# A change to a kernel

A Trainium2 kernel in raw Bass. Each change is traced through the code before it is run; then its result is given, and at the end why.

## The inputs

From the reference program:

~~~python
D_MODEL = 1024
BATCH = 1
SEQ = 512
DEPTH = 2
GRID_W = 64
CTX_LEN = 256
CHUNK = 64
GLA_HEADS = 4
GLA_DK = 64
GLA_DV = 128
GLA_GATE_RANK = 16
GLA_GATE_TAU = 16.0
ATT_Q_HEADS = 8
ATT_KV_HEADS = 2
ATT_HEAD_DIM = 64
ATT_GROUP = ATT_Q_HEADS // ATT_KV_HEADS
ROPE_AXIS_DIM = ATT_HEAD_DIM // 2
ROPE_THETA = 10000.0
Q_BLOCK = 128
HGRN_HEADS = 8
HGRN_DF = 128
HGRN_DV = D_MODEL // HGRN_HEADS
D_FF = ((8 * D_MODEL + 3 * 256 - 1) // (3 * 256)) * 256
EVEN_SIZES = (GLA_HEADS * GLA_DK, GLA_HEADS * GLA_DK, GLA_HEADS * GLA_DV, GLA_HEADS * GLA_DV, 2 * GLA_GATE_RANK,
              ATT_Q_HEADS * ATT_HEAD_DIM, ATT_KV_HEADS * ATT_HEAD_DIM, ATT_KV_HEADS * ATT_HEAD_DIM)
ODD_SIZES = (HGRN_HEADS * HGRN_DF,) * 3 + (HGRN_HEADS * HGRN_DV,) * 2
EVEN_MIX = GLA_HEADS * GLA_DV + ATT_Q_HEADS * ATT_HEAD_DIM
ODD_MIX = HGRN_HEADS * HGRN_DV
DEPTH_2 = 1
N_BRANCHES = 2
EPS = 1e-6
F32 = jnp.float32
DN_HEADS = 8
DN_DK = 128
DN_DV = 128
DN_CONV = 5
DN_CHUNK = 64
def setup_inputs(seed=0):
    out = dict(first_inputs(seed))
    for name, value in second_inputs(seed + 1).items():
        if name != "x":
            out[name + "_2"] = value
    return out
def setup_inputs(seed=0):
    import zlib
    import numpy as np
    out = dict(_drawn_inputs(seed))
    spreads = {}
    factors = {'norm_post_mix': 2.925,
     'norm_pre_ffn': 2.74,
     'norm_post_ffn': 3.254,
     'gla_b_gate': 5.496,
     'gla_out_norm': 4.129,
     'att_q_norm': 8.0,
     'att_k_norm': 8.0,
     'hgrn_lower_bounds': 8.0,
     'hgrn_out_norm': 4.314,
     'ctx_2': 3.491,
     'ada_b_2': 3.054,
     'norm1_g_2': 7.563,
     'norm2_g_2': 4.283,
     'dn_norm_g_2': 8.0,
     'q_a_norm_g_2': 8.0,
     'kv_a_norm_g_2': 8.0,
     'q_norm_g_2': 8.0,
     'k_norm_g_2': 8.0}
    for name, (base, spread) in spreads.items():
        noise = np.random.default_rng([zlib.crc32(name.encode()), seed]).standard_normal(out[name].shape)
        drawn = base * np.exp(spread * noise) if base else spread * noise
        out[name] = jnp.asarray(drawn.astype(out[name].dtype))
    for name, factor in factors.items():
        out[name] = (out[name] * factor).astype(out[name].dtype)
    return out
~~~

## The kernel

This version passes the check below. Parts that the changes do not touch are left out, as marked.

~~~python
import contextlib
import concourse.bass as bass
from concourse import mybir
F32 = mybir.dt.float32
U32 = mybir.dt.uint32
ALU = mybir.AluOpType
ACT = mybir.ActivationFunctionType
AX = mybir.AxisListType
P = 128
D = 1024
KD = D // P
CTX, LAT = 256, 512
N_TOK = CTX + LAT
TILES = N_TOK // P
CTX_TILES = CTX // P
DFF = 2816
# ... lines 17 to 32 left out
    first = 0
# ... lines 34 to 39 left out
    def __init__(self, room, sem, src):
        n, width = src.shape[1], src.shape[2]
        self.tile = room[:, 0:n * width].rearrange("p (k n) -> p k n", k=n)
        self.sem, self.src, self.loads = sem, src, 1
# ... lines 44 to 46 left out
    def __init__(self, room, sem, srcs):
        n, self.width = srcs[0].shape[1], srcs[0].shape[2]
        self.tile = room[:, 0:n * self.width * len(srcs)].rearrange("p (k n) -> p k n", k=n)
        self.sem, self.srcs, self.loads = sem, srcs, len(srcs)
# ... lines 51 to 54 left out
    def __init__(self, eng, sem):
        self.eng, self.sem, self.n = eng, sem, 0
# ... lines 57 to 70 left out
MOD_GROUPS = 4
MOD_PART = 512 // MOD_GROUPS
MOD_ROWS = [slice(P // MOD_GROUPS * g, P // MOD_GROUPS * g + 2) for g in range(MOD_GROUPS)]
# ... lines 74 to 76 left out
class Modulation:
    def __init__(self, sc, row, w, bias, mod, b0, b1):
        self.sc, self.row, self.b0, self.b1 = sc, row, b0, b1
        self.w = w.rearrange("(p k) n -> p k n", p=P)
        self.bias = bias.rearrange("(a b g c) -> g a b c", a=1, b=12, g=MOD_GROUPS)
        self.mod = mod.rearrange("r (b g c) -> g r b c", b=12, g=MOD_GROUPS)
# ... lines 83 to 88 left out
    half = KD // 2
# ... lines 90 to 99 left out
        def sb(name, *shape):
            return stack.enter_context(nc.sbuf_tensor(f"{tag}_{name}", [P, *shape], F32))
# ... lines 102 to 106 left out
        ps = stack.enter_context(nc.psum_tensor(f"{tag}_ps", [P, 8, 512], F32))
        block, S = stack.enter_context(phase(nc, tag, "z_in", "w_in*4", "z_mm", "z_taken", "s1_done", "s2_done", "s3_done", "s4_done", "t1_done", "t2_done", "t3_done", "t4_done", "product",
                                             "p1_taken", "p2_taken", "p3_taken", "p4_taken", "p5_taken", "p6_taken", "p7_taken", "c22_done", "finished", "stored*2", also=[ahead.sem]))
# ... lines 110 to 258 left out
    blocks = mod.b1 - mod.b0
    with contextlib.ExitStack() as stack:
        def sb(name, *shape):
            return stack.enter_context(nc.sbuf_tensor(f"{tag}_{name}", [P, *shape], F32))
        c = sb("c", n, KD)
        e = sb("e", n, KD)
        ident = sb("ident", P)
        wt = sb("w", blocks, KD, 512)
        ot = sb("mod", blocks, MOD_PART)
# ... lines 268 to 271 left out
        ps = stack.enter_context(nc.psum_tensor(f"{tag}_ps", [P, 8, 512], F32))
        block, S = stack.enter_context(phase(nc, tag, "cond_in", "ident_in", f"x_in*{TILES}", f"w_in*{blocks - 1}", "last_in*4", "bias_in", "gain_in", "tables_in", "cond_exp", "cond_own", "cond_done",
                                             "squared", "mean_done", "root_done", "r_done", "xn_done", "turned_a", "turned_d", "taken_a", "taken_d",
                                             "mod_mm", "mod_out", "stored", "cols_in", "mul_done", "hT_a", "hT_d"))
# ... lines 276 to 381 left out
                nc.vector.scalar_tensor_tensor(mul[:, row, :], cols[:, 1 + row, :], 1.0, cols[:, 0, :], ALU.add, ALU.mult).then_inc(S["mul_done"], 1)
# ... lines 383 to 389 left out
    def __init__(self, w, tables, sem, srcs, first):
        E = EXPERTS
        lat = TILES - CTX_TILES
        self.tile = first[:, 0:KD * E].rearrange("p (k e) -> p k e", k=KD)
        at = KD * E
        self.exps = first[:, at:at + lat * E].rearrange("p (m e) -> p m e", m=lat)
        at += lat * E
        self.red = first[:, at:at + 3 * lat].rearrange("p (j m) -> p j m", j=3)
        self.pairs, self.at = [(self.tile, w)], {}
        at = 0
        for name, src, width in srcs:
            self.at[name] = tables[:, at:at + width]
            self.pairs.append((self.at[name], src))
            at += width
        self.sem, self.loads = sem, len(self.pairs)
# ... lines 405 to 407 left out
def closing(nc, tag, xT, kt, jobs, x, y, hT, ident, gate, norm, tile0=0, width=512, ring=3, readout=None, ahead=None, then=None, router=None):
# ... lines 409 to 412 left out
    n_tiles, blocks = len(tiles), len(jobs)
    BANKS = 6
    TURNS = [(BANKS, BANKS + 1)] * (n_tiles - 1) + [(0, 1)]
    rows_used = range(2) if tile0 == 0 else range(1)
    def row_of(t):
        return 1 if t < CTX_TILES else 0
    with contextlib.ExitStack() as stack:
        def sb(name, *shape):
            return stack.enter_context(nc.sbuf_tensor(f"{tag}_{name}", [P, *shape], F32))
# ... lines 422 to 437 left out
        ps = stack.enter_context(nc.psum_tensor(f"{tag}_ps", [P, 8, 512], F32))
        block, S = stack.enter_context(phase(nc, tag, f"w_in*{2 * ring}", "first_in*3", "gates_in", "cols_in", "gate_done", "mul_done", "mm_done", "squared", "yg_done", "mean_done", "root_done",
                                             "r1_done", "x_done", "x_squared", "x_mean", "x_root", "r2_done", "xn_done", "turned_a", "turned_d", "taken_a", "taken_d", "head_done",
                                             "o_squared", "o_sum", "o_mean", "o_root", "o_r", "o_scaled", "o_done", "o_turned", "o_taken_a", "o_taken_d",
                                             "logits", "top_done", "shifted", "exp_done", "exp_sum", "inverted", also=[ahead.sem] if ahead else ()))
# ... lines 443 to 453 left out
        def _(sp):
            def weights(j):
                v, c, wd, _ = jobs[j]
                for part, (k0, k1) in enumerate(halves):
                    for parts_, src in v[part] if type(v) is tuple else ((slice(0, P), v[:, k0:k1, :]),):
                        sp.dma_start(wt[parts_, j % ring, k0:k1, 0:wd], src[:, :, c:c + wd]).then_inc(S["w_in"][2 * (j % ring) + part], 16)
            v, c, wd, _ = jobs[0]
            for n, (k0, k1) in enumerate(firsts):
                part = k0 >= kt // 2
                at = halves[part][0] if type(v) is tuple else 0
                for parts_, src in v[part] if type(v) is tuple else ((slice(0, P), v),):
                    sp.dma_start(wt[parts_, 0, k0:k1, 0:wd], src[:, k0 - at:k1 - at, c:c + wd]).then_inc(S["first_in"][n], 16)
            for row in rows_used:
                sp.dma_start(gates[:, row, :], over_partitions(mod_g[row, gate_at * D:(gate_at + 1) * D])).then_inc(S["gates_in"], 16)
# ... lines 468 to 474 stand in the diff
# ... lines 475 to 615 left out
        def _(dve):
# ... lines 617 to 627 left out
            def take(t):
# ... lines 629 to 631 left out
                for k in range(4):
                    ins = nc.vector.tensor_scalar(hT[:, 4 + k, t * P:(t + 1) * P], ps[:, TURNS[n][1], k * P:(k + 1) * P], mul[:, row, 4 + k:5 + k], cols[:, 3 + row, 4 + k:5 + k], ALU.mult, ALU.add)
                ins.then_inc(S["taken_d"], 1)
# ... lines 635 to 653 left out
            if readout is not None:
                read_out(0)
                take_o(0)
# ... lines 657 to 666 stand in the diff
                    nc.vector.tensor_tensor(gates[:, row, :], gates[:, row, :], gain_sb, ALU.mult).then_inc(S["gate_done"], 1)
                dve.wait_ge(S["gate_done"], len(rows_used))
            for j, (v, c, wd, units) in enumerate(jobs):
                last = j == blocks - 1
                for i, (t, _) in enumerate(units):
                    u = j * n_tiles + i
                    if last and gain is not None:
# ... lines 674 to 681 left out
                    if j == blocks - 2 and gain is not None:
                        if blocks > 2:
                            nc.vector.tensor_reduce(head[:, t:t + 1], parts[:, t, 0:blocks - 1], AX.X, ALU.add).then_inc(S["r1_done"], 1)
# ... lines 685 to 690 left out
                    if gain is not None:
                        dve.wait_ge(S["root_done"], i + 1)
                        nc.vector.reciprocal(r1[:, 0, t:t + 1], r1[:, 1, t:t + 1]).then_inc(S["r1_done"], 1)
                        dve.wait_ge(S["r1_done"], (n_tiles if blocks > 2 else 0) + i + 1)
# ... lines 695 to 705 left out
            if router:
# ... lines 707 to 713 left out
                nc.vector.tensor_reduce(router.red[:, 1, :], router.exps, AX.X, ALU.add).then_inc(S["exp_sum"], 1)
# ... lines 715 to 721 stand in the diff
    half = KD // 2
    lo, hi = slice(0, half), slice(half, KD)
    blocks = w_gate.shape[1] // width
    n_units = 2 * blocks
    views = [w.rearrange("(p k) n -> p k n", p=P) for w in (w_gate, w_up)]
    n_mod = 0 if mod is None else mod.b1 - mod.b0
    after, left = [], n_mod
# ... lines 729 to 732 left out
    first, second = slice(tok0, tok0 + span), slice(tok0 + span, N_TOK)
# ... lines 734 to 736 left out
    BANKS = 6
    with contextlib.ExitStack() as stack:
        def sb(name, *shape):
            return stack.enter_context(nc.sbuf_tensor(f"{tag}_{name}", [P, *shape], F32))
        wt = [home.rearrange("p (k n) -> p k n", k=KD) for home in homes]
        sums = room[:, 0:2 * 4 * half * P].rearrange("p (n s k f) -> p n s k f", n=2, s=4, k=half)
# ... lines 743 to 747 left out
        new = [extra[:, q * span:(q + 1) * span] if q < n_first else more_new[:, q - n_first, :] for q in range(6)]
# ... lines 749 to 763 stand in the diff
            return wt[n % 4][:, cols, row * P:(row + 1) * P]
        def weights_here(eng, n):
            if n == 0:
                eng.wait_ge(front.sem, 16)
# ... lines 768 to 771 left out
        def number(n, p):
            return 7 * n + ORDER.index(p) + 1
        def result(n, p):
# ... lines 775 to 780 stand in the diff
                    sp.wait_ge(S["product"], 7 * 2 * (b - 1))
# ... lines 782 to 785 left out
                if n_mod and b == 1:
# ... lines 787 to 797 stand in the diff
                    for a in range(2):
# ... lines 799 to 804 stand in the diff
        def _(pe):
            def product(n, p, lhs, rhs):
                q = number(n, p) - 1
                if q >= BANKS:
                    before, i = divmod(q - BANKS, 7)
                    pe.wait_ge(taken[ORDER[i]], before + 1)
# ... lines 811 to 813 left out
            for n in range(n_units):
                b, up = divmod(n, 2)
                s = sums[:, n % 2, :, :, :]
# ... lines 817 to 822 stand in the diff
                pe.wait_ge(S["s2_done"], n + 1)
# ... lines 824 to 832 left out
                if up:
# ... lines 834 to 847 stand in the diff
                b, up = divmod(n, 2)
# ... lines 849 to 857 left out
        def _(pool):
# ... lines 859 to 869 left out
            for n in range(n_units):
                b, up = divmod(n, 2)
# ... lines 872 to 877 stand in the diff
                        nc.gpsimd.tensor_tensor(hid[:, 2 * b + f, cols], kept(n - 1, q), kept(n, q), ALU.mult).then_inc(S["hid_made"], 1)
        @block.vector
        def _(dve):
            def weight_sums(n):
                s = sums[:, n % 2, :, :, :]
                dve.wait_ge(S["s1_done"], n + 1)
# ... lines 884 to 892 stand in the diff
            weight_sums(0)
            dve.wait_ge(S["t2_done"], 1)
            nc.vector.tensor_tensor(t4[:, :, :], b21, t2[:, :, :], ALU.subtract).then_inc(S["t4_done"], 1)
            for n in range(n_units):
                b, up = divmod(n, 2)
# ... lines 898 to 912 left out
                if up:
                    for m in range(n_mod):
                        if after[m] != b:
                            continue
                        dve.wait_ge(S["mod_mm"], m + 1)
# ... lines 918 to 924 stand in the diff
    gain_n, mod_n, shift_at, scale_at = norm
    STEPS = DFF // P // 2
    half = D // 2
    tiles = list(range(tile0, TILES))
    n_pairs = len(tiles) // 2
    couples = [(tiles[p], tiles[p + n_pairs]) for p in range(n_pairs)]
    extra = list(range(CTX_TILES)) if before is not None else []
# ... lines 932 to 934 left out
    rows_used = range(2) if tile0 == 0 else range(1)
# ... lines 936 to 946 left out
    with contextlib.ExitStack() as stack:
        def sb(name, *shape):
            return stack.enter_context(nc.sbuf_tensor(f"{tag}_{name}", [P, *shape], F32))
        raw = [home.rearrange("p (r n) -> p r n", r=2) for home in raw]
# ... lines 951 to 954 left out
        tail = small[:, 7 * KD:]
# ... lines 956 to 959 left out
        ps = stack.enter_context(nc.psum_tensor(f"{tag}_ps", [P, 8, 512], F32))
        block, S = stack.enter_context(phase(nc, tag, f"w_in*{RAW}", "gates_in", "cols_in", "before_in", "gate_done", "mul_done",
                                             "t1_done", "t2_done", "t3_done", "t4_done", "s1_done", "s2_done", "s34_done", "step", "product",
                                             "p1_taken", "p2_taken", "p3_taken", "p4_taken", "p5_taken", "p6_taken", "p7_taken", "c22_done",
                                             "y_squared", "y_mean", "y_root", "y_r", "gated", "x_done", "x_squared", "x_mean", "x_root", "x_r", "xn_done",
                                             "turned_a", "turned_d", "taken_a", "taken_d", also=early_in))
# ... lines 966 to 1219 left out
                            nc.vector.scalar_tensor_tensor(mul[:, row, :], cols[:, 1 + row, :], 1.0, cols[:, 0, :], ALU.add, ALU.mult).then_inc(S["mul_done"], 1)
# ... lines 1221 to 1254 left out
UPTO = (1, 2)
# ... lines 1256 to 1258 left out
N_TABLES = 5 + 2 * LEVELS
# ... lines 1260 to 1270 left out
        half = 1 << level
# ... lines 1272 to 1286 left out
GLA_HEADS, GLA_DK, GLA_DV, GLA_RANK, GLA_TAU = 4, 64, 128, 16, 16.0
ATT_HEADS, ATT_KV, ATT_DH = 8, 2, 64
# ... lines 1289 to 1297 left out
def even_mixer(nc, tag, hT, w_in, w_gate, b_gate, o, og, second, raw, av, cst, ident, ahead):
    N, PAIRS, DK = N_TOK, GLA_HEADS // 2, GLA_DK
# ... lines 1300 to 1355 left out
        at, out = 0, {}
# ... lines 1357 to 1361 left out
    ring = 3
    with contextlib.ExitStack() as stack:
        def sb(name, *shape):
            return stack.enter_context(nc.sbuf_tensor(f"{tag}_{name}", [P, *shape], F32))
# ... lines 1366 to 1370 left out
        acc = sb("acc", 2, TILES, P)
        state = sb("state", 10, P)
        v = sb("v", TILES, GLA_HEADS * GLA_DV)
        bias = sb("bias", 2, PAIRS)
# ... lines 1375 to 1377 left out
        ps = stack.enter_context(nc.psum_tensor(f"{tag}_ps", [P, 8, 512], F32))
        block, S = stack.enter_context(phase(nc, tag, f"w_in*{ring}", "const_in", "cleared", "mm_done", "evac", "min_done", "log_done", "g_done",
                                             "a_ready", "k_ready", "k_mixed", "q_mixed", "k_scaled", "q_scaled", "t_done", "score", "placed",
                                             "turned", "kd_done", "ds_mm", "state_done", "out_mm", "o_done", also=[ahead.sem]))
# ... lines 1382 to 1639 left out
        def _(dve):
# ... lines 1641 to 1697 left out
            def carry(p, b):
# ... lines 1699 to 1705 left out
                for i in range(i0, i1):
                    for d in range(2):
                        n = 2 * i + d
                        ds = ps[:, update_bank[b], (n - 2 * i0) * P:(n - 2 * i0 + 1) * P]
                        if i == 0:
                            ins = nc.vector.tensor_copy(state[:, n, :], ds)
                        else:
                            c = turn_order[d][i]
                            dve.wait_ge(S["state_done"], 10 * p + n - 1)
                            ins = nc.vector.scalar_tensor_tensor(state[:, n, :], state[:, n - 2, :], total[:, d, c:c + 1], ds, ALU.mult, ALU.add)
# ... lines 1716 to 1741 left out
def even_attention(nc, tag, raw, av, hT, scan, scan_gain, q_gain, k_gain, I, ident, mods, tokens, then):
    DH, N = ATT_DH, N_TOK
# ... lines 1744 to 1746 left out
    PAIRS, KEY = ATT_HEADS // 2, ATT_HEADS // 2
    scale = DH ** -0.5
# ... lines 1749 to 1759 stand in the diff
        jobs_through[u] = len(jobs)
    jobs_of = {u: [n for n, job in enumerate(jobs) if job[0] == u] for u in range(len(units))}
    with contextlib.ExitStack() as stack:
        def sb(name, *shape):
            return stack.enter_context(nc.sbuf_tensor(f"{tag}_{name}", [P, *shape], F32))
# ... lines 1765 to 1782 left out
        n_mod = len(chunks)
        assert n_mod == OPENING + sum(len(mod_at(j)) for j in range(PAIRS))
        wm = sb("wm", 2, KD, 512)
        ot = sb("mod", n_mod, MOD_PART)
        ps = stack.enter_context(nc.psum_tensor(f"{tag}_ps", [P, 8, 512], F32))
        block, S = stack.enter_context(phase(nc, tag, "gain_in", "rope_in", "sel_in", "scan_gain_in", "marks_set", "ot_set", "squares", "ss_mm", "q_rows", "q_turned", "mean_done", "root_done", "rs_done", "rk_turned", "rk_copied", "rk_mm",
                                             "k_scaled", "gained", "swapped", "roped", "scores", "max_done", "exp_done", "normed", "b_normed", "turned",
                                             "taken", "pv_done", "stored", "inverted", "rotated", "top_done",
                                             "scan_sq", "scan_sq_act", "scan_sum", "scan_mean", "scan_root", "scan_r", "scan_scaled", "scan_done", "scan_turned", "scan_taken", "mod_in*2", "bias_in", "mod_mm", "mod_out", "mod_stored", "x_in", "half_bank"))
# ... lines 1792 to 1846 left out
        def _(pe):
            def modulate(m, bank=7):
                mod = chunks[m][0]
                pe.wait_ge(S["mod_in"][m % 2], 16 * (m // 2 + 1))
                if m >= len(OPENING_BANKS):
                    pe.wait_ge(S["mod_out"], m)
                for k in range(KD):
                    for g in range(MOD_GROUPS):
                        mm = nc.tensor.matmul(ps[MOD_ROWS[g], bank, 0:MOD_PART], mod.sc[:, mod.row:mod.row + 2, k], wm[:, m % 2, k, g * MOD_PART:(g + 1) * MOD_PART],
                                              start=k == 0, stop=k == KD - 1)
                mm.then_inc(S["mod_mm"], 1)
# ... lines 1858 to 1883 left out
            nc.tensor.matmul(ps[:, 5, :], swap[:, :], raw[:, KEY, CTX:], start=True, stop=True).then_inc(S["swapped"], 1)
# ... lines 1885 to 1889 left out
            def qk(u):
# ... lines 1891 to 1896 left out
                for n, (a, k0, k1) in enumerate(pieces):
                    rows = slice(a * DH, (a + 1) * DH)
                    if n == 3:
                        pe.wait_ge(S["half_bank"], LAT_UNITS * j + order.index(t) + 1)
                    mm = nc.tensor.matmul(scores_of(u, a, k0, k1), raw[rows, j, t * P:(t + 1) * P], raw[rows, KEY, k0:k1], start=True, stop=True)
# ... lines 1902 to 1905 left out
            def other_free(u):
# ... lines 1907 to 1914 stand in the diff
                j, t = units[u]
                n_keys = keys_of(t)
                m = jobs[n][1]
                if m == 0 and u == 0:
                    pe.wait_ge(S["mod_out"], len(OPENING_BANKS))
# ... lines 1920 to 1929 left out
                for i in range(4):
                    b, kt = divmod(4 * m + i, n_keys)
# ... lines 1932 to 1935 left out
            def values(j, lat):
                if j:
# ... lines 1938 to 1944 stand in the diff
                        rows = slice(a * DH, (a + 1) * DH)
                        src = (pT if lat else pTc)[:, (1 - a) * n_keys + kt, :]
                        mm = nc.tensor.matmul(ps[rows, OTHER, 0:LAT if lat else CTX], av[:, kt, rows], src, start=kt == 0, stop=kt == n_keys - 1)
# ... lines 1948 to 1959 left out
            for u, (j, t) in enumerate(units):
# ... lines 1961 to 1967 left out
                if t >= CTX_TILES:
# ... lines 1969 to 1975 stand in the diff
                    turn_scan(2 * j + at // 2)
                if at == 0 and j:
                    pe.wait_ge(S["stored"], 2 * j)
                if at == 3 and j + 1 < PAIRS:
                    pe.wait_ge(S["roped"], j + 3)
                if at == LAT_UNITS:
                    taken(u - 1)
                    values(j, True)
# ... lines 1984 to 1990 stand in the diff
            keep_busy(nc, ps[:, TURN, :].rearrange("p (a n) -> p a n", a=4), ident, ident.unsqueeze(1).broadcast_to([P, 4, P]), 4)
        @block.scalar
        def _(act):
            def square(n):
                if n >= 2:
                    act.wait_ge(S["ss_mm"], n - 1)
                nc.scalar.activation(sq[:, n % 2, :], raw[:, tiles[n], :], ACT.Square).then_inc(S["squares"], 1)
# ... lines 1998 to 2012 left out
            act.wait_ge(S["ss_mm"], 1 + PAIRS)
            for bank, t0, t1 in ((Q_ROWS[0], 0, CTX), (Q_ROWS[1], CTX, N)):
                nc.scalar.copy(q_rows[:, t0:t1], ps[0:2 * PAIRS, bank, 0:t1 - t0]).then_inc(S["q_rows"], 1)
# ... lines 2016 to 2059 left out
        def _(dve):
            def modulated(m, bank):
                dve.wait_ge(S["mod_mm"], m + 1)
                if m == 0:
                    dve.wait_ge(S["bias_in"], 16 * MOD_GROUPS * len(mods))
                nc.vector.tensor_tensor(ot[:, m, :], ps[:, bank, 0:MOD_PART], ot[:, m, :], ALU.add).then_inc(S["mod_out"], 1)
# ... lines 2066 to 2137 left out
            for u, (j, t) in enumerate(units):
# ... lines 2139 to 2149 left out
                if u == 0:
                    modulated(len(OPENING_BANKS), OTHER)
                if j + 1 < PAIRS and at == 3:
                    dve.wait_ge(S["gained"], j + 2)
                    rope(j + 1, OTHER, j + 3)
# ... lines 2155 to 2161 stand in the diff
def odd_mixer(nc, tag, hT, w_in, bounds, o, sets, spare, cst, ident, ahead, out_gain, gain):
    H, N = HGRN_HEADS, N_TOK
    F, B = 0, 1
    LATENT = TILES - CTX_TILES
# ... lines 2166 to 2184 left out
    def tokens(what, n, first):
# ... lines 2186 to 2211 left out
        at, out, total = 0, {}, sum(share)
# ... lines 2213 to 2217 left out
    ring = 3
    with contextlib.ExitStack() as stack:
        def sb(name, *shape):
            return stack.enter_context(nc.sbuf_tensor(f"{tag}_{name}", [P, *shape], F32))
# ... lines 2222 to 2229 left out
        acc = spare[:, 0:LAT].rearrange("p (c i) -> p c i", c=LATENT)
# ... lines 2231 to 2233 left out
        ps = stack.enter_context(nc.psum_tensor(f"{tag}_ps", [P, 8, 512], F32))
        block, S = stack.enter_context(phase(nc, tag, f"w_in*{ring}", "const_in", "top_done", "bounds_exp", "bounds_done", "mm_done", "evac", "q_done",
                                             "a_ready", "k_ready", "k_mixed", "q_mixed", "k_scaled", "q_scaled", "t_done", "score", "placed",
                                             "turned", "kd_done", "ds_mm", "state_done", "out_mm", "o_done", "own", "gain_in", "gate_done",
                                             "s1_done", "s2_done", "s3_done", "s4_done", "t1_done", "t2_done", "t3_done", "t4_done", "product",
                                             "p1_taken", "p2_taken", "p3_taken", "p4_taken", "p5_taken", "p6_taken", "p7_taken", "c22_done", also=[ahead.sem]))
# ... lines 2240 to 2528 left out
        def _(dve):
# ... lines 2530 to 2623 left out
            def carry(h, b):
# ... lines 2625 to 2631 left out
                for i in range(i0, i1):
                    for d in range(2):
# ... lines 2634 to 2637 left out
                        else:
                            c = turn_order[d][i]
                            dve.wait_ge(S["state_done"], 10 * h + n - 1)
                            ins = nc.vector.scalar_tensor_tensor(state[:, n, :], state[:, n - 2, :], total[:, d, c:c + 1], ds, ALU.mult, ALU.add)
# ... lines 2642 to 2682 left out
def even_block(nc, I, hT, mix, x, cst, ident, mods, tokens, ahead, then):
    with (
        nc.sbuf_tensor("even_raw", [P, 5, N_TOK], F32) as raw,
        nc.sbuf_tensor("even_av", [P, TILES, ATT_KV * ATT_DH], F32) as av,
    ):
        W = GLA_HEADS * GLA_DV
# ... lines 2689 to 2695 stand in the diff
        nc.sbuf_tensor(f"{tag}_w", [P, 3, 2 * D], F32) as back,
        nc.sbuf_tensor(f"{tag}_hid", [P, DFF // P, N_TOK - tile0 * P], F32) as hid,
        nc.semaphore(f"{tag}_down_in0") as down_in0,
        nc.semaphore(f"{tag}_down_in1") as down_in1,
    ):
        early_in = [down_in0, down_in1]
        raw = [back[:, 1, :], back[:, 2, :], front.tile.rearrange("p k n -> p (k n)")]
        def down_load(sp):
# ... lines 2704 to 2710 stand in the diff
    half = P // 2
# ... lines 2712 to 2717 stand in the diff
    out0_jobs = columns(I["even_w_out"][0], range(TILES), rows=pair_rows)
    out0 = Ahead(first, loaded[1], out0_jobs[0][0][0][0][1][:, 0:2, 0:512])
# ... lines 2720 to 2738 stand in the diff
        front = Ahead(room1, room1_in, gate_rows[1])
        with nc.sbuf_tensor("hgrn_sets", [P, 2, 3 * LAT + 4 * N_TOK], F32) as sets:
            odd_mixer(nc, "hgrn", hT, I["odd_w_in"][0], I["hgrn_lower_bounds"], mix, sets,
                      mix[:, 0:CTX_TILES, :].rearrange("p m d -> p (m d)"), cst, ident, hgrn, I["hgrn_out_norm"][0], first[:, AHEAD - P:])
# ... lines 2743 to 2749 stand in the diff
    import numpy as np
    half = ATT_DH // 2
    inv = np.float32(10000.0) ** (-np.arange(0, half, 2, dtype=np.float32) / np.float32(half))
    row, col = np.divmod(np.arange(LAT), 64)
# ... lines 2754 to 2766 left out
QKV = 3 * D
MLA_HEADS, Q_RANK, KV_RANK, NOPE, ROPE, MLA_DV = 8, 384, 256, 128, 64, 128
MLA_DH = NOPE + ROPE
S_Z = 0
S_ALPHA = S_Z + D
# ... lines 2772 to 2777 left out
EXPERTS, EXPERT_FF = 16, 1408
SLOTS = 2 * LAT // EXPERTS
FILL, FILL_BLOCKS = 3 * P, 2
def delta_mixer(nc, tag, hT, w_in, taps, a_log, dt_bias, o, o_out, proj, spare, cst, diagonal, ident, ahead, then):
    H, N = DN_HEADS, N_TOK
    LATENT = TILES - CTX_TILES
# ... lines 2784 to 2819 left out
        def sb(name, *shape):
            return stack.enter_context(nc.sbuf_tensor(f"{tag}_{name}", [P, *shape], F32))
# ... lines 2822 to 3525 left out
        def sb(name, *shape):
            return stack.enter_context(nc.sbuf_tensor(f"{tag}_{name}", [P, *shape], F32))
# ... lines 3528 to 4045 left out
        def sb(name, *shape):
            return stack.enter_context(nc.sbuf_tensor(f"{tag}_{name}", [P, *shape], F32))
# ... lines 4048 to 4202 left out
        def sb(name, *shape):
            return stack.enter_context(nc.sbuf_tensor(f"{tag}_{name}", [P, *shape], F32))
# ... lines 4205 to 4610 left out
        def sb(name, *shape):
            return stack.enter_context(nc.sbuf_tensor(name, [P, *shape], F32))
# ... lines 4613 to 4671 left out
~~~

## The check

Each version is built for the chip and then run in the instruction-level simulator with its race detector on. The run must end, and the outputs must be finite and agree with the reference within bounds. A version can fail by a data race, a semaphore race, a deadlock, NaN or inf, wrong values, a read of memory that it has not written, or a refusal by the build. The simulator fills memory that was never written with NaN and refuses most reads of bytes that still belong to an earlier tile.

## Change 1, to the kernel above

~~~diff
--- before.py
+++ after.py
@@ -468,7 +468,7 @@
             if gain is not None:
                 sp.dma_start(gain_sb, over_partitions(gain)).then_inc(S["gates_in"], 16)
             sp.dma_start(cols[:, 0, :], column(gain_n)).then_inc(S["cols_in"], 16)
-            for row in range(2):
+            for row in rows_used:
                 sp.dma_start(cols[:, 1 + row, :], column(mod_n[row, scale_at * D:(scale_at + 1) * D])).then_inc(S["cols_in"], 16)
                 sp.dma_start(cols[:, 3 + row, :], column(mod_n[row, shift_at * D:(shift_at + 1) * D])).then_inc(S["cols_in"], 16)
             for j in range(1, blocks):
@@ -657,10 +657,10 @@
                 read_out(1)
                 take_o(1)
                 read_out(2)
-            dve.wait_ge(S["cols_in"], 16 * 5)
-            for row in range(2):
+            dve.wait_ge(S["cols_in"], 16 * (1 + 2 * len(rows_used)))
+            for row in rows_used:
                 nc.vector.scalar_tensor_tensor(mul[:, row, :], cols[:, 1 + row, :], 1.0, cols[:, 0, :], ALU.add, ALU.mult).then_inc(S["mul_done"], 1)
-            dve.wait_ge(S["mul_done"], 2)
+            dve.wait_ge(S["mul_done"], len(rows_used))
             dve.wait_ge(S["gates_in"], GATES)
             if gain is not None:
                 for row in rows_used:
@@ -715,7 +715,29 @@
                 dve.wait_ge(S["exp_sum"], 1)
                 nc.vector.reciprocal(router.red[:, 2, :], router.red[:, 1, :]).then_inc(S["inverted"], 1)
                 dve.wait_ge(S["inverted"], 1)
-def gate_up(nc, tag, hT, w_gate, w_up, hid, tok0, room, extra, front, homes, next_load, mod=None):
+class Lone:
+    RING, PAIR, ACCS = 4, 2, 2
+    def __init__(self, mod, ones, first, last, room, hid_from=None):
+        n = mod.b1 - mod.b0
+        self.mod, self.n, self.ones, self.room, self.hid_from = mod, n, ones, room, hid_from
+        self.ring_size, self.rest_size = self.RING * self.PAIR * 512, self.ACCS * 512 + n * MOD_PART
+        places = [(u, i) for u in range(first, last) for i in range(7)]
+        steps = n * KD
+        assert steps <= len(places)
+        self.at = [places[s * len(places) // steps] for s in range(steps)]
+        self.steps_of = {}
+        for s, place in enumerate(self.at):
+            self.steps_of.setdefault(place, []).append(s)
+        self.ends = [self.at[KD * j + KD - 1][0] for j in range(n)]
+    def lay(self, ring, rest):
+        self.w = ring.rearrange("p (r k n) -> p r k n", r=self.RING, k=self.PAIR)
+        self.acc = rest[:, 0:self.ACCS * 512].rearrange("p (a n) -> p a n", a=self.ACCS)
+        self.out = rest[:, self.ACCS * 512:self.rest_size].rearrange("p (b c) -> p b c", b=self.n)
+    def pieces_in(self, b):
+        return [q for q in range(self.RING, self.n * KD // self.PAIR) if -(-(self.at[self.PAIR * (q - self.RING + 1) - 1][0] + 1) // 2) == b]
+    def reduced_in(self, u):
+        return [j for j in range(self.n) if self.ends[j] + 1 == u]
+def gate_up(nc, tag, hT, w_gate, w_up, hid, tok0, room, extra, front, homes, next_load, lone, mod=None):
     width = 256
     n_tok = N_TOK - tok0
     span = n_tok // 2
@@ -749,15 +771,21 @@
         more = room[:, 2 * 4 * half * P:][:, 0:5 * span].rearrange("p (q n) -> p q n", q=5)
         gates = ({C11: new[0], C21: new[1], C12: new[2], C22: new[3]}, {C11: new[0], C21: new[4], C12: new[5], C22: more[:, 0, :]})
         ups = {C11: more[:, 1, :], C21: more[:, 2, :], C12: more[:, 3, :], C22: more[:, 4, :]}
+        if lone.hid_from is None:
+            lone.lay(sb("lone_w", lone.ring_size), lone.room)
+        else:
+            tail = hid[:, lone.hid_from:, :].rearrange("p f n -> p (f n)")
+            lone.lay(tail[:, 0:lone.ring_size], tail[:, lone.ring_size:])
         if n_mod:
-            wm = sb("wm", 2, KD, 512)
+            wm = sb("wm", 2, half, 512)
             ot = hT[:, 0:n_mod // 2, 0:2 * MOD_PART].rearrange("p k (a c) -> p k a c", a=2)
         b11, b12, b21, b22 = hT[:, lo, first], hT[:, lo, second], hT[:, hi, first], hT[:, hi, second]
         t3 = b12
         ps = stack.enter_context(nc.psum_tensor(f"{tag}_ps", [P, 8, 512], F32))
         block, S = stack.enter_context(phase(nc, tag, "w_in*4", "mod_in*2", "bias_in", "t1_done", "t2_done", "t3_done", "t4_done", "s1_done", "s3_done", "s2_done", "s4_done",
                                              "product", "p1_kept", "p2_taken", "p3_taken", "p4_taken", "p5_taken", "p6_taken", "p7_taken", "c22_made", "silu_done", "hid_made",
-                                             "mod_mm", "mod_out", "mod_stored", also=[front.sem]))
+                                             "mod_used", "mod_mm", "mod_out", "mod_stored", f"lone_in*{lone.RING}", "lone_bias", "lone_step", "lone_mm", "lone_out", "lone_stored", also=[front.sem]))
+        MOD_BANK, LONE_BANK = 6, 7
         c11_made, c12_made, c21_made, c22_made = S["p2_taken"], S["p3_taken"], S["p4_taken"], S["c22_made"]
         taken = {1: S["p1_kept"], 2: S["p2_taken"], 3: S["p3_taken"], 4: S["p4_taken"], 5: S["p5_taken"], 6: S["p6_taken"], 7: S["p7_taken"]}
         def quarter(n, row, cols):
@@ -775,6 +803,10 @@
             return ps[:, (number(n, p) - 1) % BANKS, 0:span]
         @block.sync
         def _(sp):
+            def lone_piece(q):
+                j, k0 = divmod(q * lone.PAIR, KD)
+                at = (lone.mod.b0 + j) * 512
+                sp.dma_start(lone.w[:, q % lone.RING, :, :], lone.mod.w[:, k0:k0 + lone.PAIR, at:at + 512]).then_inc(S["lone_in"][q % lone.RING], 16)
             asked = 0
             for b in range(blocks):
                 if b >= 2:
@@ -787,11 +819,24 @@
                     for g in range(MOD_GROUPS):
                         for a in range(2):
                             sp.dma_start(ot[MOD_ROWS[g], :, a, :], mod.bias[g][:, mod.b0 + a:mod.b1:2, :].broadcast_to([2, n_mod // 2, MOD_PART])).then_inc(S["bias_in"], 16)
-                while asked < n_mod and (asked < 2 or after[asked - 2] <= b - 2 or b == blocks - 1):
-                    if asked >= 2:
-                        sp.wait_ge(S["mod_mm"], asked - 1)
-                    sp.dma_start(wm[:, asked % 2, :, :], mod.w[:, :, (mod.b0 + asked) * 512:(mod.b0 + asked + 1) * 512]).then_inc(S["mod_in"][asked % 2], 16)
+                if b == 1:
+                    for g in range(MOD_GROUPS):
+                        sp.dma_start(lone.out[MOD_ROWS[g].start:MOD_ROWS[g].start + 1, :, :], lone.mod.bias[g][:, lone.mod.b0:lone.mod.b1, :]).then_inc(S["lone_bias"], 16)
+                    for q in range(lone.RING):
+                        lone_piece(q)
+                while asked < n_mod and (asked < 1 or after[asked - 1] <= b - 2 or b == blocks - 1):
+                    for part in range(2):
+                        if asked:
+                            sp.wait_ge(S["mod_mm" if part else "mod_used"], asked)
+                        sp.dma_start(wm[:, part, :, :], mod.w[:, part * half:(part + 1) * half, (mod.b0 + asked) * 512:(mod.b0 + asked + 1) * 512]).then_inc(S["mod_in"][part], 16)
                     asked += 1
+                for q in lone.pieces_in(b):
+                    sp.wait_ge(S["lone_step"], lone.PAIR * (q - lone.RING + 1))
+                    lone_piece(q)
+                if b == min(max(lone.ends) // 2 + 2, blocks - 1):
+                    sp.wait_ge(S["lone_out"], lone.n)
+                    for g in range(MOD_GROUPS):
+                        sp.dma_start(lone.mod.mod[g][0:1, lone.mod.b0:lone.mod.b1, :], lone.out[MOD_ROWS[g].start:MOD_ROWS[g].start + 1, :, :]).then_inc(S["lone_stored"], 16)
             if n_mod:
                 sp.wait_ge(S["mod_out"], n_mod)
                 for g in range(MOD_GROUPS):
@@ -799,6 +844,7 @@
                         sp.dma_start(mod.mod[g][:, mod.b0 + a:mod.b1:2, :], ot[MOD_ROWS[g], :, a, :]).then_inc(S["mod_stored"], 16)
             sp.wait_ge(S["product"], 7 * 2 * (blocks - 1))
             next_load(sp)
+            sp.wait_ge(S["lone_stored"], 16 * MOD_GROUPS)
             if n_mod:
                 sp.wait_ge(S["mod_stored"], 2 * 16 * MOD_GROUPS)
         @block.tensor
@@ -817,6 +863,14 @@
                 weights_here(pe, n)
                 product(n, 1, quarter(n, 0, lo), b11)
                 product(n, 2, quarter(n, 0, hi), b21)
+                for j in lone.reduced_in(n):
+                    pe.wait_ge(S["lone_step"], KD * (j + 1))
+                    if j:
+                        pe.wait_ge(S["lone_out"], j)
+                    for g in range(MOD_GROUPS):
+                        mm = nc.tensor.matmul(ps[MOD_ROWS[g].start:MOD_ROWS[g].start + 1, LONE_BANK, 0:MOD_PART], lone.ones, lone.acc[:, j % lone.ACCS, g * MOD_PART:(g + 1) * MOD_PART],
+                                              start=True, stop=True)
+                    mm.then_inc(S["lone_mm"], 1)
                 pe.wait_ge(S["s1_done"], n + 1)
                 pe.wait_ge(S["t1_done"], 1)
                 product(n, 5, s[:, 0, :, :], t1)
@@ -834,14 +888,15 @@
                     for m in range(n_mod):
                         if after[m] != b:
                             continue
-                        pe.wait_ge(S["mod_in"][m % 2], 16 * (m // 2 + 1))
-                        if m >= 2:
-                            pe.wait_ge(S["mod_out"], m - 1)
-                        for k in range(KD):
-                            for g in range(MOD_GROUPS):
-                                mm = nc.tensor.matmul(ps[MOD_ROWS[g], 6 + m % 2, 0:MOD_PART], mod.sc[:, mod.row:mod.row + 2, k], wm[:, m % 2, k, g * MOD_PART:(g + 1) * MOD_PART],
-                                                      start=k == 0, stop=k == KD - 1)
-                        mm.then_inc(S["mod_mm"], 1)
+                        if m:
+                            pe.wait_ge(S["mod_out"], m)
+                        for part in range(2):
+                            pe.wait_ge(S["mod_in"][part], 16 * (m + 1))
+                            for k in range(half):
+                                for g in range(MOD_GROUPS):
+                                    mm = nc.tensor.matmul(ps[MOD_ROWS[g], MOD_BANK, 0:MOD_PART], mod.sc[:, mod.row:mod.row + 2, part * half + k], wm[:, part, k, g * MOD_PART:(g + 1) * MOD_PART],
+                                                          start=part + k == 0, stop=part * half + k == KD - 1)
+                            mm.then_inc(S["mod_mm" if part else "mod_used"], 1)
         @block.scalar
         def _(act):
             for n in range(n_units):
@@ -872,6 +927,10 @@
                 if n + 1 < n_units:
                     weight_sums(n + 1)
                 if up:
+                    if lone.hid_from == 2 * b:
+                        pool.wait_ge(S["lone_step"], lone.n * KD)
+                        pool.wait_ge(S["lone_mm"], lone.n)
+                        pool.wait_ge(S["lone_stored"], 16 * MOD_GROUPS)
                     for i, (q, made, f, cols) in enumerate(((C11, c11_made, 0, hid_first), (C22, c22_made, 1, hid_second), (C21, c21_made, 1, hid_first), (C12, c12_made, 0, hid_second))):
                         pool.wait_ge(S["silu_done"], 4 * b + i + 1)
                         pool.wait_ge(made, n + 1)
@@ -884,9 +943,37 @@
                 nc.vector.tensor_tensor(s[:, 1, :, :], s[:, 0, :, :], quarter(n, 0, lo), ALU.subtract).then_inc(S["s2_done"], 1)
                 dve.wait_ge(S["s2_done"], n + 1)
                 nc.vector.tensor_tensor(s[:, 3, :, :], quarter(n, 0, hi), s[:, 1, :, :], ALU.subtract).then_inc(S["s4_done"], 1)
+            added = {}
+            def lone_step(s):
+                j, k = divmod(s, KD)
+                q = s // lone.PAIR
+                acc = lone.acc[:, j % lone.ACCS, :]
+                scale = lone.mod.sc[:, lone.mod.row, k:k + 1]
+                dve.wait_ge(S["lone_in"][q % lone.RING], 16 * (q // lone.RING + 1))
+                if k == 0:
+                    if j >= lone.ACCS:
+                        dve.wait_ge(S["lone_mm"], j - lone.ACCS + 1)
+                    nc.vector.tensor_scalar(acc, lone.w[:, q % lone.RING, k % lone.PAIR, :], scale, None, ALU.mult).then_inc(S["lone_step"], 1)
+                else:
+                    dve.wait_ge(S["lone_step"], s)
+                    nc.vector.scalar_tensor_tensor(acc, lone.w[:, q % lone.RING, k % lone.PAIR, :], scale, acc, ALU.mult, ALU.add).then_inc(S["lone_step"], 1)
+            def lone_out(j):
+                dve.wait_ge(S["lone_mm"], j + 1)
+                if j == 0:
+                    dve.wait_ge(S["lone_bias"], 16 * MOD_GROUPS)
+                for g in range(MOD_GROUPS):
+                    row = slice(MOD_ROWS[g].start, MOD_ROWS[g].start + 1)
+                    ins = nc.vector.tensor_tensor(lone.out[row, j, :], ps[row, LONE_BANK, 0:MOD_PART], lone.out[row, j, :], ALU.add)
+                ins.then_inc(S["lone_out"], 1)
             def add(n, q, p, to, done):
                 dve.wait_ge(S["product"], number(n, p))
                 nc.vector.tensor_tensor(kept(n, to), result(n, p), kept(n, q), ALU.add).then_inc(done, 1)
+                i = added[n] = added.get(n, -1) + 1
+                for s in lone.steps_of.get((n, i), ()):
+                    lone_step(s)
+                if i == 2:
+                    for j in lone.reduced_in(n):
+                        lone_out(j)
             nc.vector.tensor_tensor(t1[:, :, :], b12, b11, ALU.subtract).then_inc(S["t1_done"], 1)
             dve.wait_ge(S["t1_done"], 1)
             nc.vector.tensor_tensor(t2[:, :, :], b22, t1[:, :, :], ALU.subtract).then_inc(S["t2_done"], 1)
@@ -918,7 +1005,7 @@
                         if m == 0:
                             dve.wait_ge(S["bias_in"], 2 * 16 * MOD_GROUPS)
                         for g in range(MOD_GROUPS):
-                            ins = nc.vector.tensor_tensor(ot[MOD_ROWS[g], m // 2, m % 2, :], ps[MOD_ROWS[g], 6 + m % 2, 0:MOD_PART], ot[MOD_ROWS[g], m // 2, m % 2, :], ALU.add)
+                            ins = nc.vector.tensor_tensor(ot[MOD_ROWS[g], m // 2, m % 2, :], ps[MOD_ROWS[g], MOD_BANK, 0:MOD_PART], ot[MOD_ROWS[g], m // 2, m % 2, :], ALU.add)
                         ins.then_inc(S["mod_out"], 1)
 def down(nc, tag, hid, w, x, y, hT, ident, gate, norm, then, small, raw, hsum, early_in, tile0=0, before=None):
     mod_g, gate_at, gain = gate
@@ -1749,11 +1836,13 @@
     order = [2, 3, 4, 5, 0, 1]
     units = [(j, t) for j in range(PAIRS) for t in order]
     LAT_UNITS = TILES - CTX_TILES
-    OPENING, LOOP = 3, 4
+    OPENING = 3
     OPENING_BANKS = (7, 6)
     TURN, OTHER = 6, 7
     def mod_at(j):
-        return (0, 1, 3, 4) if j + 1 < PAIRS else (0, 1, 2, 3, 4)
+        return (1, 4) if j + 1 < PAIRS else (1, 3, 4)
+    def mods_by(j, at):
+        return OPENING + sum(len(mod_at(i)) for i in range(j)) + sum(x < at for x in mod_at(j))
     jobs, jobs_through = [], {}
     for u, (j, t) in enumerate(units):
         jobs += [(u, m) for m in range(3 if t >= CTX_TILES else 1)]
@@ -1907,8 +1996,7 @@
                 j, at = divmod(u, TILES)
                 if at == 0 and j:
                     pe.wait_ge(S["stored"], 2 * j)
-                mods_before = OPENING + LOOP * j + sum(x < at for x in mod_at(j))
-                pe.wait_ge(S["mod_out"], mods_before)
+                pe.wait_ge(S["mod_out"], mods_by(j, at))
                 if at == 3 and j + 1 < PAIRS:
                     pe.wait_ge(S["roped"], j + 3)
             def turn(u, n):
@@ -1938,7 +2026,7 @@
                     pe.wait_ge(S["stored"], 2 * j)
                 if not lat:
                     pe.wait_ge(S["stored"], 2 * j + 1)
-                pe.wait_ge(S["mod_out"], OPENING + LOOP * j + sum(x < (LAT_UNITS if lat else TILES) for x in mod_at(j)))
+                pe.wait_ge(S["mod_out"], mods_by(j, LAT_UNITS if lat else TILES))
                 n_keys = TILES if lat else CTX_TILES
                 for kt in range(n_keys):
                     for a in range(2):
@@ -1969,7 +2057,7 @@
                     pe.wait_ge(S["taken"], jobs_of[u][1] + 1)
                 if at == 2 and j + 1 < PAIRS:
                     pe.wait_ge(S["gained"], j + 2)
-                    pe.wait_ge(S["mod_out"], OPENING + LOOP * j + 2)
+                    pe.wait_ge(S["mod_out"], mods_by(j, at))
                     nc.tensor.matmul(ps[:, OTHER, :], swap[:, :], raw[:, j + 1, CTX:], start=True, stop=True).then_inc(S["swapped"], 1)
                 if at in (1, 3) and j < TILES // 2:
                     taken(u)
@@ -1984,7 +2072,7 @@
                 if at in mod_at(j):
                     if at == LAT_UNITS:
                         pe.wait_ge(S["stored"], 2 * j + 1)
-                    modulate(OPENING + LOOP * j + mod_at(j).index(at))
+                    modulate(mods_by(j, at))
                 if at == TILES - 1:
                     taken(u)
                     values(j, False)
@@ -2155,7 +2243,7 @@
                 if at in (0, 2) and j < TILES // 2:
                     read_out(2 * j + at // 2)
                 if at - 1 in mod_at(j):
-                    modulated(OPENING + LOOP * j + mod_at(j).index(at - 1), OTHER)
+                    modulated(mods_by(j, at - 1), OTHER)
                 if j + 1 < PAIRS and at == 1:
                     gained(j + 1)
 HGRN_HEADS = 8
@@ -2689,7 +2777,7 @@
         o, og = mix[:, :, 0:W], mix[:, :, W:]
         even_mixer(nc, "gla", hT, I["even_w_in"][0], I["gla_w_gate"][0], I["gla_b_gate"][0], o, og, x, raw, av, cst, ident, ahead)
         even_attention(nc, "att0", raw, av, hT, mix, I["gla_out_norm"][0], I["att_q_norm"][0], I["att_k_norm"][0], I, ident, mods, tokens, then)
-def feed_forward(nc, tag, x, hT, y, ident, I, layer, mod, later, norm, first, then, tile0, front, before=None):
+def feed_forward(nc, tag, x, hT, y, ident, I, layer, mod, later, lone, norm, first, then, tile0, front, before=None):
     steps = DFF // P // 2
     down_rows = I["ffn_w_down"][layer].rearrange("(k p) n -> p k n", p=P)
     with (
@@ -2704,7 +2792,7 @@
             for n, landed in enumerate(early_in):
                 sp.dma_start(raw[n].rearrange("p (r n) -> p r n", r=2), down_rows[:, n::steps, :]).then_inc(landed, 16)
         gate_up(nc, f"{tag}_up", hT, I["ffn_w_gate"][layer], I["ffn_w_up"][layer], hid, tile0 * P, y[:, :, :].rearrange("p m d -> p (m d)"), first,
-                front, [raw[2], back[:, 0, :], raw[0], raw[1]], down_load, later)
+                front, [raw[2], back[:, 0, :], raw[0], raw[1]], down_load, lone, later)
         down(nc, f"{tag}_down", hid, I["ffn_w_down"][layer], x, y, hT, ident, (mod, 5, I["norm_post_ffn"][layer]), norm, then, first[:, 3 * AHEAD // 4:],
              raw, back[:, 0, :], early_in, tile0, before)
 def pair_rows(w):
@@ -2712,6 +2800,7 @@
     heads = w[GLA_HEADS * GLA_DV:, :].rearrange("(a j p) n -> a p j n", a=2, p=half)
     scan = w[0:GLA_HEADS * GLA_DV, :].rearrange("(k p) n -> p k n", p=P)
     return ((slice(0, P), scan),), ((slice(0, half), heads[0]), (slice(half, P), heads[1]))
+LONE_FROM = 14
 def first_block(nc, I, x, hT, mix, cst, ident, sc, mod2, first, loaded):
     by_feature = "(p k) n -> p k n"
     gla = Ahead(first, loaded[0], I["even_w_in"][0].rearrange(by_feature, p=P)[:, :, E_Z:E_Z + 2 * GLA_RANK])
@@ -2720,19 +2809,22 @@
     hgrn = AheadPieces(first, loaded[0], [I["odd_w_in"][0].rearrange(by_feature, p=P)[:, 0:2, i * D:i * D + P] for i in range(3)])
     dn = Ahead(first, loaded[1], I["w_in_2"][0].rearrange(by_feature, p=P)[:, 0:6, D:D + P])
     mods = [nc.dram_tensor(f"mod{layer}", (2, 6 * D), F32).ap() for layer in range(2)]
+    ones_col = cst[:, UPTO[0], P - 1:P]
     tokens = ((x[:, 0:CTX_TILES, :], I["ctx"][0].rearrange("(m p) d -> p m d", p=P)),
               (x[:, CTX_TILES:, :], I["x"][0].rearrange("(m p) d -> p m d", p=P)))
     by_tile = [src[:, m, :] for _, src in tokens for m in range(src.shape[1])]
     opening(nc, "n0", (I["c"][0], I["c_ctx"], I["c_2"][0], I["c_ctx_2"]), by_tile, I["tables"], cst, sc, x, mix, hT,
             Modulation(sc, 0, I["mod_w"][0], I["mod_b"][0], mods[0], 0, 4), mods[0], I["norm_pre_mix"][0], gla.load)
     even_block(nc, I, hT, mix, x[:, :, :].rearrange("p m d -> p (m d)"), cst, ident,
-               (Modulation(sc, 0, I["mod_w"][0], I["mod_b"][0], mods[0], 4, 12), Modulation(sc, 0, I["mod_w"][1], I["mod_b"][1], mods[1], 0, 12)), tokens, gla, out0.load)
+               (Modulation(sc, 0, I["mod_w"][0], I["mod_b"][0], mods[0], 4, 12), Modulation(sc, 0, I["mod_w"][1], I["mod_b"][1], mods[1], 0, 4)), tokens, gla, out0.load)
     gate_rows = [I["ffn_w_gate"][layer].rearrange("(p k) n -> p k n", p=P)[:, :, 0:2 * P] for layer in range(2)]
     with nc.sbuf_tensor("ffn0_front", [P, 2 * D], F32) as room0, nc.semaphore("ffn0_front_in") as room0_in:
         front = Ahead(room0, room0_in, gate_rows[0])
         closing(nc, "out0", hT, KD, out0_jobs, x, mix, hT, ident,
                 (mods[0], 2, I["norm_post_mix"][0]), (I["norm_pre_ffn"][0], mods[0], 3, 4), ahead=out0, then=front.load)
+        later0 = Modulation(sc, 0, I["mod_w"][1], I["mod_b"][1], mods[1], 4, 12)
         feed_forward(nc, "ffn0", x, hT, mix, ident, I, 0, mods[0], None,
+                     Lone(later0, ones_col, 2, 12, None, LONE_FROM),
                      (I["norm_pre_mix"][1], mods[1], 0, 1), first, hgrn.load, 0, front)
     latent = range(CTX_TILES, TILES)
     with nc.sbuf_tensor("ffn1_front", [P, 2 * D], F32) as room1, nc.semaphore("ffn1_front_in") as room1_in:
@@ -2743,7 +2835,9 @@
             gates = sets[:, 0, 0:(TILES - CTX_TILES) * D].rearrange("p (m d) -> p m d", d=D)
             closing(nc, "out1", hT, KD, columns(I["odd_w_out"][0], latent), x, mix, hT, ident,
                     (mods[1], 2, I["norm_post_mix"][1]), (I["norm_pre_ffn"][1], mods[1], 3, 4), CTX_TILES, readout=gates, then=front.load)
-        feed_forward(nc, "ffn1", x, hT, mix, ident, I, 1, mods[1], Modulation(sc, 2, I["ada_w_2"][0], I["ada_b_2"][0], mod2, 0, 12),
+        later1 = Modulation(sc, 2, I["ada_w_2"][0], I["ada_b_2"][0], mod2, 4, 12)
+        feed_forward(nc, "ffn1", x, hT, mix, ident, I, 1, mods[1], Modulation(sc, 2, I["ada_w_2"][0], I["ada_b_2"][0], mod2, 0, 4),
+                     Lone(later1, ones_col, 1, 19, x[:, 0:CTX_TILES, :].rearrange("p m d -> p (m d)")),
                      (I["norm1_g_2"][0], mod2, 0, 1), first, dn.load, CTX_TILES, front, before=I["ctx_2"][0].rearrange("(m p) d -> p m d", p=P))
     return dn
 def rope_tables():
~~~

### Trace

1. Inventory, in the diff's order.
- `closing`: `cols`/`mul` loops go from two rows to `rows_used`; the DVE waits become `16 * (1 + 2 * len(rows_used))` and `len(rows_used)`.
- `Lone` is new: ring, accumulators, output, schedule. `gate_up` gains `lone`.
- `gate_up` storage: `lone.lay`; `wm` becomes `[2, half, 512]`; banks 6 and 7 are named; new semaphores `mod_used`, `lone_*`.
- SP: `lone_piece`, bias loads, split `wm` loads, stores, final wait.
- PE: reduction into bank 7; modulation in two parts, all in bank 6.
- Pool: waits before writing `hid` at `lone.hid_from`.
- DVE: `lone_step`, `lone_out`, calls inside `add`; `MOD_BANK`.
- Attention: `LOOP` goes, `mod_at` shrinks, `mods_by` arrives.
- Callers: attention takes `mods[1]` blocks 0 to 4; the rest goes to `Lone`.

2. `closing`. With `tile0 == CTX_TILES`, `rows_used` is `range(1)`: one gain load plus two gives 48, and the wait is `16 * 3`. One `mul_done` increment meets a wait of 1. `row_of(t)` gives 0 for every tile from 2 up, so row 1 of `mul` is not needed by `take`. Does another engine still wait for two `mul_done`? The scalar lines that would show it are left out; no printed line asks for two.

3. Row 1 of DRAM. `Lone` stores only `mod[g][0:1, ...]` for blocks 4 to 12, so chunks 2 to 5 have no row 1. Layer 1's `out1` and `ffn1` run from `CTX_TILES`, reading row 0. The context tiles of `ffn1`'s `down` use `mod2` chunks 0 and 1, blocks 0 to 3, which the ordinary two-row `Modulation(..., 0, 4)` stores. `ffn0`'s next norm uses `mods[1]` chunks 0 and 1, which attention stores for both rows. Later `mod2` readers are left out.

4. Attention counts. `chunks` holds 8 + 4 = 12. `OPENING` 3, plus 2·3 + 3, is 12. `mods_by`: j=0 gives 3 (at 1) and 4 (at 4); j=1 gives 5, 6; j=3 gives 9, 10, 11 at 1, 3, 4. PE and DVE use the same number, DVE one unit later. Does dropping the modulation at 3 lose an order over bank 7 after `rope`? PE still has `pe.wait_ge(S["roped"], j + 3)` at 3, before `values` at 4. At 0, `stored` 2j is still waited for where j is not 0, and `pe.wait_ge(S["taken"], jobs_of[u][1] + 1)` still stands before the modulation at 1, so that modulation follows the last reader. `swap` at 2 waits `mods_by(j, 2)`, which includes the chunk from at 1, evacuated at 2. Closed.

5. Storage. Ring 4·2·512 = 4096 floats, rest 2·512 + 8·128 = 2048. In `ffn0`, `hid[:, 14:, :]` is 8·768 = 6144: an exact fit. In `ffn1`, `x[:, 0:2, :]` is 2048: exact. `wm` falls from 8192 floats to 4096 and `lone_w` adds 4096, so `ffn1` grows by nothing.

6. Schedule. `ffn0`: 64 steps on 70 places over units 2 to 11. Step 0 is at (2,0), step 7 at place 7 = (3,0), step 16 at place 17 = (4,3), step 63 at place 68 = (11,5). `ffn1`: 126 places, units 1 to 18; step 63 is at place 124 = (18,5). Are there seven `add` calls per unit? The calls are left out, but the completions `p2` to `p7` and `c22_made` make seven, and `p1_kept` is a keep. This fits index 0 to 6.

7. SP ring. Piece q waits `lone_step >= 2(q-3)`, which is both steps of piece q-4. `lone_in` for slot q%4 is waited at `16 * (q // 4 + 1)`, one DMA in flight per slot semaphore. Can SP block itself? `pieces_in(b)` takes pieces whose predecessor ends in units 2b-2 or 2b-1. At b=2 that is units 2 and 3, whose weights were requested at b=1. For `ffn1`, piece 4 waits for step 1 in unit 1 at b=1, and unit 1's weights belong to b=0. The product wait at b covers units up to 2b-3, and every piece these use was requested in an earlier pass, because units rise with q. Last: q=31 follows step 55, place 60, unit 10, b=6 in `ffn0`; place 108, unit 16, b=9 in `ffn1`. No cycle.

8. Accumulators. Step k>0 has `dve.wait_ge(S["lone_step"], s)`, so the in-place read follows the prior write, as the Trainium skill's VectorE page demands on one engine. Step 0 of j≥2 waits `lone_mm >= j - 1`, meaning reduction j-2 is finished. In `ffn0`, j=2 starts at (4,3); reduction 0 is in PE unit 4 after products 1 and 2. It needs `lone_step` 8, reached in unit 3. PE for j=1 waits `lone_out` 1, made at unit 4, `i == 2`. Ends are 8.75 or 15.75 places apart, so two reductions never share a unit. Last: end 11, reduction at unit 12; end 18, reduction at unit 19, below 22.

9. Bank 7. Four M=1 matmuls at partitions 0, 32, 64, 96, each `start=True`; the Trainium skill's PSUM page makes the cleared region per bank and quadrant, so they do not disturb each other. DVE reads after `lone_mm`, PE rewrites after `lone_out`. Products use banks 0 to 5. `lone.out` rows are filled by four bias DMAs, waited at 64 before the first add. Only those rows are stored.

10. The ones operand. `cst[:, UPTO[0], P-1:P]` is all ones if the table is k ≤ i over 128. State is one per tile in the printed scan, which agrees; the table's construction is left out. Feature p·8+k pairs `w[:, k]` with `sc[:, row, k]`, so the sum is correct.

11. Split modulation. Part 0 reload waits `mod_used >= asked`, part 1 `mod_mm >= asked`; each sits on the last matmul of its part, and matmuls complete in order. PE waits `mod_in[part] 16 * (m + 1)`, one load per chunk. `start` falls at part 0, k 0, `stop` at 7. PE waits `mod_out >= m` before reusing bank 6. The reload at b comes no earlier than two blocks after its use, except at the last b, where the weights are already requested.

12. Overwriting the tail of `hid`. Pool first writes row 14 at b=7. It waits `lone_step` 64, `lone_mm` 8, `lone_stored` 64. SP stores at min(11//2 + 2, 10) = 7, after `lone_out` 8 from unit 12, and needs only product 84 (units 0 to 11) before that. Pool is then at unit 15, so nothing SP needs waits behind it. Readers and loads of the region are all covered through those counts.

13. Weighing. No printed line yields a fault. Residual risk sits in left-out lines: a scalar wait on `mul_done`, later `mod2` readers, and the ones table. The riskiest new access is Pool's write over ring, accumulators and output in `hid`, closed by `pool.wait_ge(S["lone_stored"], 16 * MOD_GROUPS)` with its two neighbours. The forecast is a pass.

Verdict before the run: it passes the check (chance of passing: 79 in 100).

### Result

The version passed the check.

## Why change 1 passed

A near version deadlocked:

~~~text
DeadlockException: Deadlock detected!
simulate(): machine quiescent with 5 timeline(s) still parked — deadlock:
  Core 0: SP is stuck at I-12083 (EventSemaphore, just after kernel.py:2793): ffn1_up_lone_stored0 (Sem213) is 0 and must be >= 64. Nothing found on this core adds to it under that name.
  Core 0: DVE is stuck at I-14373 (EventSemaphore, just after kernel.py:970): barrier_Pool_Activation_PE_DVE_SP_release (Sem97) is 0 and must be >= 1. PL I-14378 (EventSemaphore) would add 4, but comes 1 instruction after I-14377, where PL is stuck; 19 more instructions would add to it.
[cut]
~~~

From that version to this one:

~~~diff
--- before.py
+++ after.py
@@ -834,5 +834,5 @@
                     sp.wait_ge(S["lone_step"], lone.PAIR * (q - lone.RING + 1))
                     lone_piece(q)
-                if b == max(lone.ends) // 2 + 2:
+                if b == min(max(lone.ends) // 2 + 2, blocks - 1):
                     sp.wait_ge(S["lone_out"], lone.n)
                     for g in range(MOD_GROUPS):
~~~

The easiest place to break is the store of `lone.out` in `ffn1`. After its loop SP has `sp.wait_ge(S["lone_stored"], 16 * MOD_GROUPS)`, which is 64, and the only increments are the four store DMAs inside `if b == min(max(lone.ends) // 2 + 2, blocks - 1):`.

`blocks` is 2816/256 = 11, so b runs 0 to 10. `ffn0` uses `Lone(..., 2, 12, ...)`: its last end is 11, and 11//2 + 2 = 7, inside the loop. `ffn1` uses `Lone(..., 1, 19, ...)`: step 63 falls on place 124, unit 18, and 18//2 + 2 = 11, one past the last b. The `min` brings it to 10.

The near version compared with 11, so for `ffn1` the branch never ran. Its message matches: `ffn1_up_lone_stored0` is 0, "must be >= 64", and "Nothing found on this core adds to it under that name". The printed lines do not name `ffn0`. DVE is parked on a barrier release, likely because SP never arrived.

At b = 10 the wait on `lone_out` 8 can be met. The last reduction is in unit 19, block 9, so it needs no later SP pass. The weight loads themselves are left out, but the run passed.

The rule comes from the code and the message: a wait needs increments that are actually issued.

The trace in hindsight. The forecast was right. The deciding spot was passed over, though. Step 12 evaluated the store's condition for `ffn0` only ("min(11//2 + 2, 10) = 7"); no step put 18 into it, where the uncapped value is 11 and the cap of 10 acts. Steps 6 and 8 held what was needed: end 18 and reduction at unit 19. Step 7's "No cycle" covered the ring pieces, not the store.

Steps 2, 3, 6, 7, 10 and 11 leaned partly on left-out lines: a possible other `mul_done` wait, later `mod2` readers, seven `add` calls, the ones table, and when weights are requested. The pass settles these for the simulator; the chip is not run.

To carry over. When stores are issued in one chosen pass of a loop and waited for after it, compute that pass number for every caller's schedule and check that it lies inside the loop's range.
